# A change to a kernel

A Trainium2 kernel in raw Bass. Each change is traced through the code before it is run; then its result is given, and at the end why.

## The inputs

From the reference program:

~~~python
D_MODEL = 1024
BATCH = 1
SEQ = 256
DEPTH = 2
CHUNK = 64
MEM_LEN = 256
N_MIXERS = 2
N_A = (DEPTH + 1) // 2
N_B = DEPTH // 2
D_LRU = D_MODEL // 2
LRU_BLOCKS = 8
LRU_BLK = D_LRU // LRU_BLOCKS
CONV_WIDTH = 4
LRU_C = 8.0
FOX_HEADS = 8
FOX_HD = 64
FOX_WIDTH = FOX_HEADS * FOX_HD
Q_BLOCK = 128
XA_HEADS = 4
XA_HD = 128
XA_WIDTH = XA_HEADS * XA_HD
D_FF = 4 * D_MODEL
EPS = 1e-6
NEG_INF = -1e30
HG_HEADS = 4
HG_DIM = 128
HG_WIDTH = HG_HEADS * HG_DIM
HG_CHUNK = 64
NSA_HEADS = 8
NSA_KV_HEADS = 2
NSA_GROUP = NSA_HEADS // NSA_KV_HEADS
NSA_DIM = 64
NSA_WIDTH = NSA_HEADS * NSA_DIM
NSA_KV_WIDTH = NSA_KV_HEADS * NSA_DIM
CMP_LEN = 32
CMP_STRIDE = 16
CMP_HIDDEN = 256
SLC_LEN = 64
SLC_TOP = 16
SLC_QBLOCK = 32
WINDOW = 512
SWA_QBLOCK = 128
N_BRANCH = 3
MIX_WIDTH = HG_WIDTH + NSA_WIDTH
D_FF_2 = ((8 * D_MODEL + 3 * 256 - 1) // (3 * 256)) * 256
ROPE_THETA = 10000.0
RMS_EPS = 1e-6
NEG = -1e30
FORCED_SCORE = 1e9
IN_WIDTH = sum(IN_SPLITS)
_drawn_inputs = setup_inputs
def setup_inputs(seed=0):
    out = dict(first_inputs(seed))
    for name, value in second_inputs(seed + 1).items():
        if name != "x":
            out[name + "_2"] = value
    return out
def setup_inputs(seed=0):
    import zlib
    import numpy as np
    out = dict(_drawn_inputs(seed))
    spreads = {}
    factors = {'norm_mem': 7.459,
     'xa_q_gain': 8.0,
     'xa_k_gain': 8.0,
     'b_rgate': 31.944,
     'b_igate': 26.403,
     'fox_q_gain': 8.0,
     'fox_k_gain': 8.0,
     'hg_lb_logits_2': 28.389,
     'hg_gnorm_2': 12.535,
     'q_gain_2': 8.0,
     'k_gain_2': 8.0,
     'cmp_pe_k_2': 8.0,
     'cmp_pe_v_2': 12.547,
     'b_forget': 30.8,
     'norm_ffn_2': 6.295}
    for name, (base, spread) in spreads.items():
        noise = np.random.default_rng([zlib.crc32(name.encode()), seed]).standard_normal(out[name].shape)
        drawn = base * np.exp(spread * noise) if base else spread * noise
        out[name] = __import__('jax').numpy.asarray(drawn.astype(out[name].dtype))
    for name, factor in factors.items():
        out[name] = (out[name] * factor).astype(out[name].dtype)
    return out
~~~

## The kernel

This version passes the check below. Parts that the changes do not touch are left out, as marked.

~~~python
from contextlib import ExitStack
import concourse.bass as bass
import numpy as np
from concourse import mybir
ACT = mybir.ActivationFunctionType
ALU = mybir.AluOpType
AX = mybir.AxisListType
F32 = mybir.dt.float32
F32R = mybir.dt.float32r
U32 = mybir.dt.uint32
P = 128
T = 256
TT = T // P
D = 1024
KT = D // P
# ... lines 16 to 28 left out
NCMP = (T - 32) // 16 + 1
# ... lines 30 to 35 left out
for _n, _w in (("ident", 128), ("mask", 256), ("tri", 128), ("ones", 128), ("cos", 64), ("sin", 64), ("ccos", 32),
               ("csin", 32), ("cadd", 2 * NCMP), ("cmul", 2 * NCMP), ("hmask", 7 * 64), ("bd", 8)):
# ... lines 38 to 64 left out
        self.bank, self.turn, self.pos, self.need = bank, turn, None, None
def program(nc, a):
    ctx = ExitStack()
    with ctx:
# ... lines 69 to 76 left out
        with nc.sbuf_tensor("mixf", [P, 2 * KT * T], F32) as mixf:
# ... lines 78 to 119 left out
        bank_full = [sem(f"bank_full{i}") for i in range(8)]
        bank_free = [sem(f"bank_free{i}") for i in range(8)]
        turn_hi = sem("turn_hi")
        events = {}
        def ev(name):
            if name not in events:
                events[name] = sem("ev_" + name)
            return events[name]
        counts = {}
        def chain(eng, name, ins):
            counts[name] = counts.get(name, 0) + 1
            ins.then_inc(ev(name), 1)
            eng.wait_ge(ev(name), counts[name])
        ATTENTION = {"ma0": (4, False, True), "ma1": (4, False, True), "fa": (8, True, False),
                     "sl2": (8, True, True), "sw2": (8, True, True), "sl3": (8, True, True), "sw3": (8, True, True)}
        def steps_of(tags):
            steps = []
            for which, tag in enumerate(tags):
                H, causal, _ = ATTENTION[tag]
                i = 0
                for tt in range(TT):
                    klen = (tt + 1) * P if causal else T
                    n = BLK // klen
                    for h0 in range(0, H, n):
                        steps.append((tag, i, tt, h0, n, klen, which))
                        i += 1
            return steps
        fills = {}
        per_bank = [0] * 8
        units = []
        lo_done = []
        pool_units = []
        state = {"pos": 0, "used": 0}
        def open_fill(name, bank):
            per_bank[bank] += 1
            assert name not in fills, name
            fills[name] = Fill(bank, per_bank[bank])
            return fills[name]
        MEM = ({"xq": 3, "mk": 5, "mv": 6}, {"xq": 3, "mk": 5, "mv": 6})
        PROBS = {"ma0": 3, "fa": 0, "ma1": 0, "sl2": 6, "sw2": 6, "sl3": 6, "sw3": 6}
        TURNED = {"ma0": 5, "fa": 1, "ma1": 1, "sl2": 11, "sw2": 11, "sl3": 11, "sw3": 11}
        def ring(table, tag, i):
            return scr[:, table[tag] * SLOT + (i % 2) * BLK:table[tag] * SLOT + (i % 2 + 1) * BLK]
        def probs(tag, n):
            return ring(PROBS, tag, n)
        def turned(tag, n):
            return ring(TURNED, tag, n)
        def memT(i, which):
            return slot(((9, 1), (7, 4))[i][which], 1024)
        xflat = xn[:, :, :].rearrange("p t d -> p (t d)")
        pairs_, windows_, chid = xflat[:, 0:512], xflat[:, 512:1728], xflat[:, 0:512]
        kT_, qT_ = mixf[:, 0:1024], mixf[:, 1024:2048]
        kcr, kcx = mixf[:, 3072:3200], mixf[:, 3200:3264]
        rope_a, rope_b, nsin = mixf[:, 2048:2432], mixf[:, 2432:2816], mixf[:, 2816:2880]
        cvals, cpT, chrep = mixf[:, 2048:2560], mixf[:, 2560:2816], mixf[:, 2048:2048 + 16 * NCMP]
        AX_ = xflat[:, 1024:1536]
        identr = HT[0][:, :, :, :].rearrange("p a b c -> p (a b c)")[:, 640:768]
        maskr = HT[0][:, :, :, :].rearrange("p a b c -> p (a b c)")[:, 768:896]
        def q_pair(h):
            return qT_[:, h // 2 * T:(h // 2 + 1) * T]
        block = ctx.enter_context(nc.Block())
        @block.tensor
        def _(pe):
            def fill(name, bank):
                f = open_fill(name, bank)
                if f.turn > 1:
                    pe.wait_ge(bank_free[bank], f.turn - 1)
                return PS[bank]
            def close(name, ins):
                f = fills[name]
                ins.then_inc(bank_full[f.bank], 1)
                f.pos = state["used"] + 1 if state["pos"] else 1 - AHEAD
                f.need = state["pos"]
            def read_out(name):
                pe.wait_ge(bank_free[fills[name].bank], fills[name].turn)
            def unit(src, nk, pooled=False):
                g = state["pos"]
                units.append(src)
                state["pos"] = g + 1
                if pooled:
                    pool_units.append(g)
                    lo_done.append((pool_lo, len(pool_units)))
                else:
                    lo_done.append((split_lo, g + 1 - len(pool_units)))
                pe.wait_ge(*lo_done[g])
                w = src.shape[1] // nk
                hi = whi[:, g % NSPLIT, 0:nk * w].rearrange("p (k n) -> p k n", k=nk)
                lo = wlo[:, g % NSPLIT, 0:nk * w].rearrange("p (k n) -> p k n", k=nk)
                return g, hi, lo, w
            def products(out, xh, xl, wh, wl, first, last, begun=None):
                m = pe.matmul(out, xh, wh, start=first, stop=False)
                if begun is not None:
                    m.then_inc(unit_used, begun)
                    state["used"] += 1
                pe.matmul(out, xh, wl, start=False, stop=False)
                return pe.matmul(out, xl, wh, start=False, stop=last)
            def tok(pair):
                return lambda k, tt: (pair[0][:, k, tt * P:(tt + 1) * P], pair[1][:, k, tt * P:(tt + 1) * P])
            def linear(names, banks, srcs, nk, lhs, k0=0, kn=None, opened=True, closed=True, behind=None):
                kn = len(srcs) * nk if kn is None else kn
                outs = [PS[fills[n].bank] if not opened else fill(n, b) for n, b in zip(names, banks)]
                for i, src in enumerate(srcs):
                    g, hi, lo, w = unit(src, nk)
                    for j in range(nk):
                        k = k0 + i * nk + j
                        for tt, name in enumerate(names):
                            xh, xl = lhs(k, tt)
                            begun = 1 if j == 0 and tt == 0 and g else None
                            last = closed and k == kn - 1
# ... lines 229 to 358 left out
            def out_rows(tag, tt, lo, bank=6):
                turn(f"{tag}.{tt}", bank + tt, [xn[:, tt, lo + j * P:lo + (j + 1) * P] for j in range(4)])
            def attend(tags, specs, between, turn_banks=(6, 7), weave=None, first=None):
# ... lines 362 to 397 left out
                for n in range(len(steps) + 1):
                    if n in between:
                        between[n]()
                    if n + 1 < len(steps):
                        scores(n + 1)
                        if weave:
                            weave(n, 0)
                    if (n, 1) in between:
                        between[(n, 1)]()
                    if n < len(steps):
                        turns(n)
                        if weave:
                            weave(n, 1)
                    if (n, 2) in between:
                        between[(n, 2)]()
                    if n > 0:
                        values(n - 1)
                        if weave:
                            weave(n, 2)
# ... lines 417 to 535 left out
            def mem_rows(i, tt):
                read_out(f"ma{i}.o{tt}")
                out_rows(f"mo{i}", tt, 512)
# ... lines 539 to 586 left out
            def fox_rows():
                for tt in range(TT):
                    read_out(f"fa.o{tt}")
                    out_rows("fo", tt, 0, 0)
# ... lines 591 to 594 left out
            attend(["fa", "ma1"], {
# ... lines 596 to 598 left out
                "ma1": mem_spec(1)}, {3: lambda: mem_queries(1), 4: lambda: mem_keys(1), 5: lambda: mem_ready(1, 2),
                                      7: lambda: mem_ready(1), (8, 1): fox_rows, (9, 2): fox_out,
                                      10: lambda: (mem_rows(1, 0), next(out_left))},
                   weave=values_tile, first=lambda: next(values_left))
# ... lines 603 to 609 left out
            for L in (2, 3):
# ... lines 611 to 646 left out
                def hgrn_out(tt):
# ... lines 648 to 652 left out
                        read_out(f"lev{L}.{LEVELS}")
                    AT = slot(10, 1024).rearrange("p (t h q) -> p t h q", t=2, h=4)
                    vr = slot(4, 1024)
                    out = fill(f"ho{L}.{tt}", 7)
                    for h in range(4):
                        o = out[:, h * P:(h + 1) * P]
                        if tt == 1:
                            pe.matmul(o, AX_[:, h * P:(h + 1) * P], vr[:, h * P:(h + 1) * P], start=True, stop=False)
                        m = pe.matmul(o, AT[:, tt, h, :], vr[:, tt * BLK + h * P:tt * BLK + (h + 1) * P],
                                      start=(tt == 0), stop=True)
                    close(f"ho{L}.{tt}", m)
                def ch_turned():
                    read_out(f"ch{L}.0")
                    read_out(f"ch{L}.1")
                    turn(f"chT{L}", 3, [chid[0:2 * NCMP, j * P:(j + 1) * P] for j in range(4)])
                def cmp_keys_values():
                    pe.wait_ge(ev("chrep"), i + 1)
                    chT = sm("chT", 4 * 2 * NCMP).rearrange("p (j n) -> p j n", j=4)
                    rep_ = chrep.rearrange("p (m n) -> p m n", m=2)
                    out = fill(f"kvc{L}", 3)
                    for m_ in range(2):
                        pe.matmul(out[0:2 * NCMP, 0:64], chT[:, m_, :], w2c[:, i, 0, m_, :], start=(m_ == 0), stop=(m_ == 1))
                    for m_ in range(2):
                        mm = pe.matmul(out[0:8 * NCMP, 64:128], rep_[:, m_, :], w2c[:, i, 1, m_, :],
                                       start=(m_ == 0), stop=(m_ == 1))
                    close(f"kvc{L}", mm)
                def cmp_keys_turned():
                    pe.wait_ge(ev("kcr"), i + 1)
                    turn(f"kcT{L}", 3, [kcr[0:2 * NCMP, :]])
                def cmp_scores(tt):
                    if tt == 0:
                        read_out(f"kcT{L}")
                        fill(f"cs{L}", 3)
                    for h in range(0, 8, 2):
                        at = (tt * 8 + h) * NCMP
                        m = pe.matmul(PS[3][:, at:at + 2 * NCMP], q_pair(h)[:, tt * P:(tt + 1) * P], sm("kcT", 2 * NCMP),
                                      start=True, stop=True)
                    if tt == 1:
                        close(f"cs{L}", m)
                def cmp_probs():
                    pe.wait_ge(ev("cprobs"), i + 1)
                    turn(f"cpT{L}", 3, [sm("cp", 16 * NCMP)[:, tt * 8 * NCMP:(tt + 1) * 8 * NCMP] for tt in range(TT)])
                def cmp_out(tt):
                    if tt == 0:
                        pe.wait_ge(ev("cvals"), i + 1)
                        read_out(f"cpT{L}")
                    out = fill(f"co{L}.{tt}", (3, 7)[tt])
                    for half in range(2):
                        at = slice(half * T, (half + 1) * T)
                        m = pe.matmul(out[:, at], cpT[0:8 * NCMP, tt * P:(tt + 1) * P], cvals[0:8 * NCMP, at],
                                      start=True, stop=True)
# ... lines 704 to 710 stand in the diff
                flat = tuple(h[:, :, :, :].rearrange("p a b c -> p (a b c)") for h in HT)
                def side():
                    yield from windows_by_unit(1, flat)
                    yield from by_tile([f"hi{L}.0", f"hi{L}.1"], (0, 1), [a[w][16 + u] for u in range(4)], tok(XT))
                    yield from by_tile([f"hg{L}.0", f"hg{L}.1"], (0, 1), [a[w][20 + u] for u in range(4)], tok(XT))
                tiles_left = side()
                def weave(n, s):
                    if s < 2 and (n, s) != (0, 0):
                        next(tiles_left, None)
                def keys_turned():
                    pe.wait_ge(ev("zrow"), 2 * i + 1)
                    turn(f"zT{L}.k", 6, [slot(11, 512)[:, ty * T + tt * P:ty * T + (tt + 1) * P]
                                         for ty in range(2) for tt in range(TT)])
                def queries_turned(tt):
                    pe.wait_ge(ev("zrow"), 2 * i + 2)
                    turn(f"zT{L}.q{tt}", 7 - tt, [slot(6, 1024)[:, tt * BLK + j * P:tt * BLK + (j + 1) * P] for j in range(4)])
                names = [f"B{L}.0", f"B{L}.1"]
                block_by_token(f"A{L}", w, 2, tok(XT), [0, 1], after_norm(k), True,
                               [(names, [2, 3], [a[f"w_d{L}"][0]], 2, tok(XT), True, False)])
                linear(names, [2, 3], [a[f"w_d{L}"][1 + u] for u in range(3)], 2, tok(XT), 2, KT, opened=False,
                       behind={0: cmp_turned})
                feature_pairs(f"hf{L}", (4, 5), [a[w][u] for u in range(4)], {})
                pe.wait_ge(ev("xclo"), i + 1)
                for _ in windows_by_unit(0, flat):
                    pass
                block_of(f"nq{L}", w, 3, tok(XT), [2, 3], {1: keys_turned})
                feature_pairs(f"hq{L}", (0, 1), [a[w][4 + u] for u in range(4)],
                              {2: lambda: queries_turned(0), 3: lambda: queries_turned(1)})
                read_out(f"zT{L}.k")
                read_out(f"zT{L}.q0")
                pe.wait_ge(ev("masked"), L)
                def other_heads():
                    next(tiles_left)
                    read_out(f"zT{L}.q1")
                attend([f"sl{L}", f"sw{L}"], {
                    f"sl{L}": (64, P, q_pair,
                               lambda h: kT_[:, (h % 2) * T:(h % 2 + 1) * T],
                               lambda h, t: slot(2, 1024)[:, t * BLK + 384 + (h % 2) * 64:t * BLK + 448 + (h % 2) * 64],
                               [2, 2]),
                    f"sw{L}": (64, P, q_pair,
                               lambda h: kT_[:, (2 + h % 2) * T:(3 + h % 2) * T],
                               lambda h, t: slot(3, 1024)[:, t * BLK + 128 + (h % 2) * 64:t * BLK + 192 + (h % 2) * 64],
                               [2, 2])},
                    {(0, 1): lambda: level(0, 0), (0, 2): lambda: level(0, 1),
                     (1, 1): lambda: level(1), (2, 1): lambda: level(2),
                     (2, 2): lambda: (ch_turned(), level(3)), (3, 1): lambda: level(4), (3, 2): cmp_keys_values,
# ... lines 757 to 771 stand in the diff
        @block.sync
        def _(sp):
            sp.dma_start(x[:, 0, :], a["x"][0:P, :]).then_inc(ev("xin0"), 16)
            for g, src in enumerate(units):
                if g == 1:
                    sp.dma_start(ident, a["const"][:, 0:P]).then_inc(ev("ident"), 16)
                    sp.dma_start(x[:, 1, :], a["x"][P:T, :]).then_inc(ev("xin1"), 16)
                if g >= NRAW:
                    sp.wait_ge(*lo_done[g - NRAW])
                sp.dma_start(raw[:, g % NRAW, 0:src.shape[1]], src).then_inc(landed[g % NRAW], 16)
            for tt in range(TT):
                for nb in range(2):
                    f = fills[f"y3.{nb}.{tt}"]
                    sp.wait_ge(bank_free[f.bank], f.turn)
                sp.dma_start(a["out"][tt * P:(tt + 1) * P, :], x[:, tt, :]).then_inc(ev("stored"), 16)
            sp.wait_ge(ev("stored"), 32)
        @block.scalar
        def _(act):
            st = {"g": 0, "hi": 0}
            def splits(n):
                while st["g"] < min(n, len(units)):
                    g = st["g"]
                    w = units[g].shape[1]
                    act.wait_ge(landed[g % NRAW], 16 * (g // NRAW + 1))
                    if g >= NSPLIT:
                        act.wait_ge(unit_used, g - NSPLIT + 1)
                    act.activation(whi[:, g % NSPLIT, 0:w], raw[:, g % NRAW, 0:w], ACT.Copy).then_inc(split_hi, 1)
                    st["g"] += 1
            def full(name):
                f = fills[name]
                splits(f.pos + AHEAD)
                act.wait_ge(bank_full[f.bank], f.turn)
                return PS[f.bank]
            def free(name, ins):
                ins.then_inc(bank_free[fills[name].bank], 1)
            def copy_out(name, dst, src=None):
                ps = full(name)
                free(name, act.activation(dst, ps[:, :] if src is None else src(ps), ACT.Copy))
            def hi(name, dst, n=4, w=P, scale=1.0):
                ps = full(name)
                src = ps[:, 0:n * w].rearrange("p (k t) -> p k t", k=n)
                act.activation(dst, src, ACT.Copy, scale=scale).then_inc(turn_hi, 1)
            def mask_in(n):
                f = fills[f"n{n}.0.0"]
                act.wait_ge(bank_full[f.bank], f.turn)
                act.activation(identr, ident, ACT.Copy)
                act.activation(maskr, cst("mask", P, P), ACT.Copy).then_inc(ev("masked"), 1)
            def norm_hi(k, tt, pair):
                for h in range(2):
                    hi(f"n{k}.{tt}.{h}", pair[0][:, 4 * h:4 * h + 4, tt * P:(tt + 1) * P])
            def squares(tt, h, src):
                act.activation(xn[:, tt, h * BLK:(h + 1) * BLK], src[:, h * BLK:(h + 1) * BLK], ACT.Square, scale=D ** -0.5,
                               accum_out=sm("ssq", 4)[:, 2 * tt + h:2 * tt + h + 1]).then_inc(ev("ssq"), 1)
            def soft(tags, between):
                steps = steps_of(tags)
                base = cnt["s"]
                def exps(n):
                    tag, i, tt, h0, nh, klen, which = steps[n]
                    H, causal, scaled = ATTENTION[tag]
                    splits(fills[f"{tag}.s{i}"].pos + AHEAD)
                    act.wait_ge(ev("maxed"), base + n + 1)
                    for j in range(nh):
                        c = tt * H + h0 + j
                        src = PS[fills[f"{tag}.s{i}"].bank][:, j * klen:(j + 1) * klen]
                        kw = {"scale": sm("cq", 16)[:, c:c + 1]} if scaled else {}
                        m = act.activation(probs(tag, n)[:, j * klen:(j + 1) * klen], src, ACT.Exp,
                                           bias=sm(f"nmax{which}", 16)[:, c:c + 1],
                                           accum_out=sm(f"rsum{which}", 16)[:, c:c + 1], **kw)
                    free(f"{tag}.s{i}", m)
                exps(0)
                for n in range(len(steps)):
                    if n in between:
                        between[n]()
                    if n + 1 < len(steps):
                        exps(n + 1)
                    tag, i = steps[n][0:2]
                    copy_out(f"{tag}.t{i}", turned(tag, n))
                cnt["s"] += len(steps)
# ... lines 850 to 855 left out
            def mlp_side(L, blocks, kts, squared):
# ... lines 857 to 865 left out
                for j in range(1, blocks):
# ... lines 867 to 876 left out
                    if wide and not squared:
                        for f in range(2):
                            act.wait_ge(bank_free[fills[f"h{L}.{j}.{f}"].bank], fills[f"h{L}.{j}.{f}"].turn)
# ... lines 880 to 885 left out
                    else:
                        for f in (2, 3):
                            act.wait_ge(bank_free[fills[f"h{L}.{j}.{f}"].bank], fills[f"h{L}.{j}.{f}"].turn)
# ... lines 889 to 892 left out
            for tt in range(TT):
# ... lines 894 to 896 left out
                if tt == 0:
                    copy_out("gcol", sm("gcol", KT), lambda ps: ps[:, 0:KT])
                    act.wait_ge(bank_free[fills["gcol"].bank], fills["gcol"].turn)
# ... lines 900 to 946 left out
            act.wait_ge(bank_free[fills["rg0.1"].bank], fills["rg0.1"].turn)
# ... lines 948 to 983 left out
            soft(["ma0"], {0: mem_values_in})
            for tt in range(TT):
                hi(f"mo0.{tt}", MX[0][:, 4:8, tt * P:(tt + 1) * P])
            def norm_x(rows, lastturn, k):
                for tt in range(TT):
                    for nb in range(2):
                        f = fills[f"{rows}.{nb}.{tt}"]
                        splits(fills[f"{rows}.1.1"].pos + AHEAD if tt else f.pos + AHEAD)
                        act.wait_ge(bank_free[f.bank], f.turn)
# ... lines 993 to 1035 left out
            soft(["fa", "ma1"], {0: lambda: rows_in("xq1", squares_, slot(3, 1024), (0,)),
# ... lines 1037 to 1043 left out
            for L in (2, 3):
# ... lines 1045 to 1097 left out
                def hidden_in(kv):
                    ps = full(f"ch{L}.{kv}")
                    act.activation(chid[0:2 * NCMP, kv * 256:(kv + 1) * 256], ps[0:2 * NCMP, 0:256], ACT.Tanh,
# ... lines 1101 to 1110 left out
                def ch_in():
                    ps = full(f"chT{L}")
                    free(f"chT{L}", act.activation(
                        sm("chT", 4 * 2 * NCMP).rearrange("p (j n) -> p j n", j=4),
                        ps[:, :].rearrange("p (j n) -> p j n", j=4)[:, :, 0:2 * NCMP], ACT.Copy, scale=0.5))
# ... lines 1116 to 1118 left out
                def cmp_exps():
                    act.wait_ge(ev("cd"), i + 1)
                    act.activation(sm("cp", 16 * NCMP), sm("cp", 16 * NCMP), ACT.Exp).then_inc(ev("cexp"), 1)
                def cmp_in():
                    ps = full(f"kvc{L}")
                    act.activation(sm("kc", 64)[0:2 * NCMP, :], ps[0:2 * NCMP, 0:64], ACT.Copy)
                    free(f"kvc{L}", act.activation(sm("vc", 64)[0:8 * NCMP, :], ps[0:8 * NCMP, 64:128], ACT.Copy))
                def hgrn_in(tt):
                    ps = full(f"ho{L}.{tt}")
                    act.activation(slot(8, 1024)[:, tt * BLK:(tt + 1) * BLK], ps[:, :], ACT.Square).then_inc(ev("hosq"), 1)
                    copy_out(f"ho{L}.{tt}", slot(9, 1024)[:, tt * BLK:(tt + 1) * BLK])
                def gates_in():
                    for tt in range(TT):
                        ps = full(f"hg{L}.{tt}")
                        act.activation(slot(5, 1024)[:, tt * BLK:(tt + 1) * BLK], ps[:, :], ACT.Tanh,
                                       scale=0.5).then_inc(ev("hgt"), 1)
                def rows_hi(n, tt):
                    if n == "hr":
                        hi(f"hr{L}.{tt}", MX[0][:, 0:4, tt * P:(tt + 1) * P], scale=sm("gncol", 2)[:, i:i + 1])
                    else:
                        hi(f"nr{L}.{tt}", MX[0][:, 4:8, tt * P:(tt + 1) * P])
                soft([f"sl{L}", f"sw{L}"],
                     {2: lambda: hidden_in(1), 3: ch_in, 4: cmp_in,
                      6: lambda: (values_in(),
                                  copy_out(f"kcT{L}", sm("kcT", 2 * NCMP), lambda ps: ps[:, 0:2 * NCMP])),
                      8: lambda: (hgrn_in(0), cmp_exps()), 9: lambda: hgrn_in(1),
                      10: lambda: (copy_out(f"cpT{L}", cpT[0:8 * NCMP, :], lambda ps: ps[0:8 * NCMP, 0:T]), gates_in())})
                for n in ("hr", "nr"):
# ... lines 1147 to 1152 left out
        def _(pool):
# ... lines 1154 to 1186 left out
            def taken(name):
                pool.wait_ge(bank_free[fills[name].bank], fills[name].turn)
# ... lines 1189 to 1225 left out
            for L in (2, 3):
# ... lines 1227 to 1235 left out
                def cmp_key_rows():
                    n30 = 2 * NCMP
# ... lines 1238 to 1263 left out
        def _(dve):
# ... lines 1265 to 1275 left out
            def full(name, further=NSPLIT):
                f = fills[name]
                splits(min(f.pos + AHEAD, f.need + further))
                dve.wait_ge(bank_full[f.bank], f.turn)
                return PS[f.bank]
            def free(name, ins, wait=False):
                ins.then_inc(bank_free[fills[name].bank], 1)
                if wait:
                    dve.wait_ge(bank_free[fills[name].bank], fills[name].turn)
# ... lines 1285 to 1331 left out
            def soft(tags, between, slowly=False):
                steps = steps_of(tags)
                for n, (tag, i, tt, h0, nh, klen, which) in enumerate(steps):
                    H, causal, scaled = ATTENTION[tag]
                    ps = full(f"{tag}.s{i}", 0 if n or slowly else NSPLIT)
                    c = tt * H + h0
                    mx = sm("mx", 16)[:, c:c + nh]
                    nm = sm(f"nmax{which}", 16)[:, c:c + nh]
                    m = dve.tensor_reduce(mx if scaled else nm, ps[:, 0:nh * klen].rearrange("p (h k) -> p h k", h=nh),
                                          AX.X, ALU.max, negate=True)
                    if scaled:
                        chain(dve, "v_chain", m)
                        m = dve.tensor_tensor(nm, mx, sm("cq", 16)[:, c:c + nh], ALU.mult)
                    m.then_inc(ev("maxed"), 1)
                    st["cap"] = fills[f"{steps[n + 1][0]}.s{steps[n + 1][1]}"].pos + AHEAD if n + 1 < len(steps) else len(units)
                    if n in between:
                        between[n]()
                    f = fills[f"{tag}.s{i}"]
                    splits(min(f.pos + AHEAD, f.need + n + 1) if slowly else f.pos + AHEAD)
                    st["cap"] = len(units)
            def weights_of(tags, tag, tt, gate=None):
# ... lines 1353 to 1356 left out
                dve.wait_ge(bank_free[f.bank], f.turn)
# ... lines 1358 to 1380 left out
            def mlp_side(L, blocks, kts, squared, acts):
# ... lines 1382 to 1399 left out
                for j in range(1, blocks):
# ... lines 1401 to 1416 left out
                    else:
# ... lines 1418 to 1422 left out
                        for f in range(2):
                            dve.wait_ge(bank_free[fills[f"h{L}.{j}.{2 + f}"].bank], fills[f"h{L}.{j}.{2 + f}"].turn)
# ... lines 1425 to 1442 left out
            for tt in range(TT):
                norm_rows(0, tt, x[:, tt, :])
                dve.wait_ge(bank_free[fills["gcol"].bank], fills["gcol"].turn)
# ... lines 1446 to 1501 left out
            dve.wait_ge(bank_free[fills["rg1.1"].bank], fills["rg1.1"].turn)
            dve.wait_ge(bank_free[fills["rg1.0"].bank], fills["rg1.0"].turn)
# ... lines 1504 to 1538 left out
            soft(["ma0"], {1: second_gains, 3: lambda: rows_out(["ma0"], "ma0", 0, xn[:, 0, 512:1024])}, True)
# ... lines 1540 to 1581 left out
            dve.wait_ge(bank_free[fills["mk1.1"].bank], fills["mk1.1"].turn)
# ... lines 1583 to 1586 left out
            soft(x1, {2: lambda: fox_sums(6, sm("cq", 16)[:, 0:8], squares_, P, P ** -0.5), 3: lambda: fox_rows(0), 5: lambda: dve.wait_ge(ev("frstd"), 6),
# ... lines 1588 to 1595 left out
            for L in (2, 3):
# ... lines 1597 to 1613 left out
                n30 = 2 * NCMP
                def freed(name):
                    splits(fills[name].pos + AHEAD)
                    dve.wait_ge(bank_free[fills[name].bank], fills[name].turn)
# ... lines 1618 to 1621 left out
                freed(f"cT{L}")
# ... lines 1623 to 1625 left out
                for kv in range(2):
                    dst = W[:, kv, 0:512].rearrange("p (j c) -> p j c", j=16)[:, :, 0:n30].rearrange("p j (g n) -> p j g n", g=2)
                    pe_ = cg(f"pe{L}", 16 * kv, 16)
                    for half in range(2):
                        at = slice(8 * half, 8 * half + 8)
                        src = kk[:, kv, :, 8 * half:8 * half + 8 * NCMP].rearrange("p g (n j) -> p j g n", j=8)
                        m = dve.tensor_tensor(dst[:, at], src, bc(bc(pe_[:, at], 2, 2), 3, NCMP), ALU.add)
# ... lines 1633 to 1640 left out
                for tt in range(TT):
                    freed(f"B{L}.{tt}")
# ... lines 1643 to 1665 left out
                def decays():
                    for b in range(2):
                        freed(f"hf{L}.{b}")
# ... lines 1669 to 1673 left out
                def queries():
                    for b in range(2):
                        ps = full(f"hq{L}.{b}")
                        dve.wait_ge(ev("hqt"), 2 * i + b + 1)
                        q = Q[:, b * BLK:(b + 1) * BLK]
                        free(f"hq{L}.{b}", dve.scalar_tensor_tensor(q, q, 1.0, ps[:, :], ALU.add, ALU.mult), True)
                AT = slot(10, 1024).rearrange("p (g q) -> p g q", g=8)
                def take(l):
                    ps = full(f"lev{L}.{l}", 0)
                    f = fills[f"lev{L}.{l - 1}" if l > 1 else f"lev{L}.0.1"]
                    dve.wait_ge(bank_free[f.bank], f.turn)
# ... lines 1685 to 1692 left out
                def diagonal(tt):
                    ps = full(f"lev{L}.0.{tt}")
                    free(f"lev{L}.0.{tt}", dve.tensor_tensor(
                        AT[:, 4 * tt:4 * tt + 4, :], ps[:, :].rearrange("p (h q) -> p h q", h=4),
                        bc(ident, 1, 4), ALU.mult))
                def advance(l):
                    if l == 1:
                        dve.tensor_tensor(QF, Q, F, ALU.mult).then_inc(ev("xlev"), 1)
                        return
                    f = fills[f"lev{L}.{l - 1}"]
                    splits(f.need)
                    dve.wait_ge(bank_full[f.bank], f.turn)
                    if l <= LEVELS:
                        m_ = 1 << (l - 2)
                        v = lambda t: t.rearrange("p (n two m) -> p n two m", two=2, m=m_)
                        G = decay_of[l - 1].rearrange("p (n two) -> p n two", two=2)
                        if l > 2:
                            dve.wait_ge(ev("decay_of"), (LEVELS - 2) * i + l - 2)
                        dve.tensor_tensor(v(KS)[:, :, 0, :], v(KS)[:, :, 0, :], bc(G[:, :, 1], 2, m_), ALU.mult)
                        dve.tensor_tensor(v(QF)[:, :, 1, :], v(QF)[:, :, 1, :], bc(G[:, :, 0], 2, m_),
                                          ALU.mult).then_inc(ev("xlev"), 1)
                    take(l - 1)
                    if l < LEVELS:
                        dve.tensor_tensor(decay_of[l], G[:, :, 0], G[:, :, 1], ALU.mult).then_inc(ev("decay_of"), 1)
                    splits(f.pos + AHEAD)
                def ch_silu(kv):
                    ps = full(f"ch{L}.{kv}")
                    dve.wait_ge(ev("cht"), 2 * i + kv + 1)
                    c_ = chid[0:n30, kv * 256:(kv + 1) * 256]
                    free(f"ch{L}.{kv}", dve.scalar_tensor_tensor(c_, c_, 1.0, ps[0:n30, 0:256], ALU.add, ALU.mult))
                def cmp_values():
                    freed(f"chT{L}")
                    chT = sm("chT", 4 * n30).rearrange("p (j g n) -> p j g n", j=4, g=2)
                    rep_ = chrep.rearrange("p (m r g n) -> p m r g n", m=2, g=2, r=4)
                    for m_ in range(2):
                        m = dve.tensor_copy(rep_[:, m_], bc(chT[:, 2 + m_], 1, 4))
                    m.then_inc(ev("chrep"), 1)
                def key_sums():
                    splits(fills[f"kvc{L}"].pos + AHEAD)
                    dve.wait_ge(ev("kcsq"), i + 1)
                    step(dve.tensor_reduce(sm("rkc", 1)[0:n30, :], sm("kct", 64)[0:n30, :], AX.X, ALU.add))
                    means(sm("rkc", 1)[0:n30, :], 64).then_inc(ev("kcsum"), 1)
                n120 = 8 * NCMP
                def cmp_values_in():
                    freed(f"kvc{L}")
                    dve.tensor_tensor(by_groups(cvals[0:n120, :]), bc(bc(sm("vc", 64)[0:n120, :], 1, 4), 1, 2),
                                      bc(cst("bd")[0:n120, :].rearrange("p (r g) -> p g r", r=4), 3, 64),
                                      ALU.mult).then_inc(ev("cvals"), 1)
                cp = sm("cp", 16 * NCMP)
                cth = cp.rearrange("p (t h n) -> p t h n", t=2, h=8)
                cv = cp.rearrange("p (h n) -> p h n", n=NCMP)
                def cmp_scores():
                    ps = full(f"cs{L}")
                    free(f"cs{L}", dve.tensor_tensor(cth, ps[:, 0:2 * n120].rearrange("p (t h n) -> p t h n", t=2, h=8),
                                                     bc(cst("cadd").rearrange("p (t n) -> p t n", t=2), 2, 8), ALU.add), True)
                    m16 = sm("cmax", 16)
                    step(dve.tensor_reduce(m16, cv, AX.X, ALU.max))
                    step(dve.tensor_tensor(cv, cv, bc(m16, 2, NCMP), ALU.subtract))
                    dve.tensor_tensor(cv, cv, bc(sm("cq", 16), 2, NCMP), ALU.mult).then_inc(ev("cd"), 1)
                ng = sm("ng", 48).rearrange("p (t h b) -> p t h b", t=2, b=3)
                ng0 = sm("ng", 48).rearrange("p (c b) -> p c b", b=3)[:, :, 0]
                def cmp_probs():
                    dve.wait_ge(ev("cexp"), i + 1)
                    m16 = sm("cinv", 16)
                    step(dve.tensor_reduce(m16, cv, AX.X, ALU.add))
                    step(dve.reciprocal(m16, m16))
                    step(dve.tensor_tensor(m16, m16, ng0, ALU.mult))
                    step(dve.tensor_tensor(cth, cth, bc(cst("cmul").rearrange("p (t n) -> p t n", t=2), 2, 8), ALU.mult))
                    dve.tensor_tensor(cv, cv, bc(m16, 2, NCMP), ALU.mult).then_inc(ev("cprobs"), 1)
# ... lines 1762 to 1768 stand in the diff
                        hgrn_rows(tt)
                def hgrn_sums(tt):
                    splits(fills[f"ho{L}.{tt}"].pos + AHEAD)
                    dve.wait_ge(ev("hosq"), 2 * i + tt + 1)
                    m = dve.tensor_reduce(sm("rho", 8)[:, 4 * tt:4 * tt + 4],
                                          slot(8, 1024)[:, tt * BLK:(tt + 1) * BLK].rearrange("p (h d) -> p h d", h=4),
                                          AX.X, ALU.add)
                    step(m)
                    if tt == 1:
# ... lines 1778 to 1784 stand in the diff
                        m = dve.scalar_tensor_tensor(xn[:, tt, h * P:(h + 1) * P], ho[:, at],
                                                     sm("rho", 8)[:, 4 * tt + h:4 * tt + h + 1], sg[:, at],
                                                     ALU.mult, ALU.mult)
                    m.then_inc(ev("hrow"), 1)
                tags = [f"sl{L}", f"sw{L}"]
                def branch(b, tt):
                    tag = tags[b - 1]
                    ps = full(f"{tag}.o{tt}")
                    r = weights_of(tags, tag, tt, ng[:, tt, :, b])
                    dst = xn[:, tt, 512:1024]
                    t_ = dst if b == 1 else hrow[:, tt, :]
                    free(f"{tag}.o{tt}", dve.tensor_tensor(by_groups(t_), by_pairs(ps[:, :]),
                                                           bc(r.rearrange("p (r g) -> p g r", r=4), 3, 64), ALU.mult), True)
                    if b == 2:
                        m = dve.tensor_tensor(dst, dst, t_, ALU.add)
                        if tt == 0:
                            step(m)
                        else:
                            m.then_inc(ev("nrow"), 1)
                def cmp_add(tt):
                    ps = full(f"co{L}.{tt}")
                    dst = xn[:, tt, 512:1024]
                    free(f"co{L}.{tt}", dve.tensor_tensor(dst, ps[:, :], dst, ALU.add), True)
                def rows_lo(n, tt):
                    if n == "hr":
                        lo(f"hr{L}.{tt}", MX, lambda t: t[:, 0:4, tt * P:(tt + 1) * P], scale=sm("gncol", 2)[:, i:i + 1])
                    else:
                        lo(f"nr{L}.{tt}", MX, lambda t: t[:, 4:8, tt * P:(tt + 1) * P])
                decays()
                ch_silu(0)
                freed(f"nq{L}.0")
                freed(f"nq{L}.1")
                dve.wait_ge(ev("sqq"), 2 * (i + 1))
                step(dve.tensor_reduce(sm("cq", 16), hq(16, 64), AX.X, ALU.add))
                means(sm("cq", 16), 64, 0.125).then_inc(ev("qsum"), 1)
                q_, Zq, Tq = heads(slot(4, 1024)), heads(slot(6, 1024)), heads(slot(5, 1024))
                dve.tensor_tensor(Zq, q_, bc(Ra[:, 0], 2, 8), ALU.mult)
# ... lines 1822 to 1830 stand in the diff
                            5: lambda: (key_sums(), advance(6), advance(7)),
                            6: lambda: (cmp_values_in(), advance(8)),
                            7: lambda: (advance(9), branch(1, 1)),
# ... lines 1834 to 1842 stand in the diff
                norm_x(f"out{L}", k + 1)
                mlp_side(L, FFN_BLOCKS, 2, False, acts)
            for tt in range(TT):
                residual("y3", tt)
def _units(w, nk):
    k, n = w.shape
    b = min(n, BLK)
    return np.ascontiguousarray(
        w.reshape(k // (nk * P), nk, P, n // b, b).transpose(3, 0, 2, 1, 4).reshape(-1, P, nk * b))
def _constants():
    c = np.zeros((P, NCONST), np.float32)
    def put(name, v):
        at, w = CONST[name]
        v = np.asarray(v, np.float32).reshape(len(v), -1)
        c[:v.shape[0], at:at + w] = v
    s, t = np.arange(P)[:, None], np.arange(P)[None, :]
    put("ident", s == t)
    put("mask", np.concatenate([np.zeros((P, P)), np.where(t <= s, 0.0, NEG)], 1))
    put("tri", s <= t)
    put("ones", np.ones((P, P)))
    half = 32
    freqs = (np.float32(10000.0) ** (-np.arange(half, dtype=np.float32) / np.float32(half))).astype(np.float32)
    def angles(pos):
        return (pos.astype(np.float32)[:, None] * freqs[None, :]).astype(np.float32)
    ang = angles(np.arange(T)).reshape(TT, P, half).transpose(1, 0, 2)
    put("cos", np.cos(ang).reshape(P, -1))
    put("sin", np.sin(ang).reshape(P, -1))
    cend = np.arange(NCMP) * 16 + 31
    put("ccos", np.cos(angles(np.tile(cend, 2))))
    put("csin", np.sin(angles(np.tile(cend, 2))))
    seen = (cend[None, None, :] <= np.arange(T).reshape(TT, P, 1)).transpose(1, 0, 2)
    put("cadd", np.where(seen, 0.0, NEG))
    put("cmul", seen)
    lev = np.zeros((P, 7, 64))
    for l in range(7):
        m = 1 << l
        k, q = np.arange(P)[:, None], np.arange(64)[None, :]
        lev[:, l] = (k // (2 * m) == q // m) & (k % (2 * m) < m)
    put("hmask", lev)
    put("bd", (np.arange(8 * NCMP)[:, None] // NCMP) == np.arange(8)[None, :])
    return c
def kernel(**inputs):
    import numpy as _np
    import concourse.bacc as _bacc
    from concourse import mybir as _mybir
    from concourse.bass_utils import run_bass_kernel_spmd as _run
    v = {n: _np.asarray(t) for n, t in inputs.items()}
    cat = _np.concatenate
    arr = {"x": v["x"][0], "mem": v["mem"][0], "const": _constants()}
    arr["gains"] = cat([v["norm_mix"][0:1], v["norm_mem"][0:1], v["norm_mlp"][0:1], v["norm_mix"][1:2], v["norm_mem"][1:2],
                        v["norm_mlp"][1:2], v["norm_mix_2"][0:1], v["norm_ffn_2"][0:1], v["norm_mix_2"][1:2],
# ... lines 1894 to 1921 left out
    for L in (2, 3):
# ... lines 1923 to 1943 left out
~~~

## The check

Each version is built for the chip and then run in the instruction-level simulator with its race detector on. The run must end, and the outputs must be finite and agree with the reference within bounds. A version can fail by a data race, a semaphore race, a deadlock, NaN or inf, wrong values, a read of memory that it has not written, or a refusal by the build. The simulator fills memory that was never written with NaN and refuses most reads of bytes that still belong to an earlier tile.

## Change 1, to the kernel above

~~~diff
--- before.py
+++ after.py
@@ -704,7 +704,7 @@
                     close(f"co{L}.{tt}", m)
                 def hgrn_rows(tt):
                     pe.wait_ge(ev("hrow"), 2 * i + tt + 1)
-                    out_rows(f"hr{L}", tt, 0)
+                    out_rows(f"hr{L}", tt, 0, 4)
                 def hgrn_read():
                     for tt in range(TT):
                         read_out(f"hr{L}.{tt}")
@@ -757,15 +757,15 @@
                      (4, 1): lambda: level(5), (4, 2): lambda: level(6), (5, 1): lambda: level(7), (5, 2): cmp_keys_turned,
                      (6, 1): lambda: level(8), 7: lambda: hgrn_out(0),
                      (7, 1): lambda: cmp_scores(0), (7, 2): lambda: cmp_scores(1), (8, 1): lambda: hgrn_out(1),
-                     (9, 1): cmp_probs, (10, 1): lambda: cmp_out(0), (10, 2): lambda: cmp_out(1),
-                     12: lambda: hgrn_rows(0)}, (6, 6), weave, other_heads)
+                     (9, 1): cmp_probs, (11, 1): lambda: cmp_out(0), (11, 2): lambda: hgrn_rows(0),
+                     12: lambda: hgrn_rows(1)}, (6, 6), weave, other_heads)
                 def last_rows(tt):
                     if tt == 0:
                         read_out(f"co{L}.0")
                     else:
                         pe.wait_ge(ev("nrow"), i + 1)
                     out_rows(f"nr{L}", tt, 512)
-                hgrn_rows(1)
+                cmp_out(1)
                 hgrn_read()
                 out_proj(L, f"w_o{L}", k + 1, last_rows, f"nr{L}")
                 mlp(L, f"w_m{L}", f"w_n{L}", FFN_BLOCKS, 2, False, k + 1)
@@ -1762,7 +1762,7 @@
                 sg, ho = slot(5, 1024), slot(9, 1024)
                 def gates():
                     for tt in range(TT):
-                        ps = full(f"hg{L}.{tt}")
+                        ps = full(f"hg{L}.{tt}", 0)
                         dve.wait_ge(ev("hgt"), 2 * i + tt + 1)
                         g_ = sg[:, tt * BLK:(tt + 1) * BLK]
                         free(f"hg{L}.{tt}", dve.scalar_tensor_tensor(g_, g_, 1.0, ps[:, :], ALU.add, ALU.mult), True)
@@ -1778,7 +1778,7 @@
                         means(sm("rho", 8), P, 0.5).then_inc(ev("hosum"), 1)
                 def hgrn_rows(tt):
                     if tt == 0:
-                        freed(f"ho{L}.1")
+                        dve.wait_ge(bank_free[fills[f"ho{L}.1"].bank], fills[f"ho{L}.1"].turn)
                         dve.wait_ge(ev("horstd"), i + 1)
                     for h in range(4):
                         at = slice(tt * BLK + h * P, tt * BLK + (h + 1) * P)
@@ -1822,9 +1822,8 @@
                 dve.tensor_tensor(Tq[:, :, :, 0:32], q_[:, :, :, 32:64], bc(Rb[:, 0, :, 0:32], 2, 8), ALU.mult)
                 step(dve.tensor_tensor(Tq[:, :, :, 32:64], q_[:, :, :, 0:32], bc(Rb[:, 0, :, 32:64], 2, 8), ALU.mult))
                 dve.tensor_tensor(slot(6, 1024), slot(6, 1024), slot(5, 1024), ALU.add).then_inc(ev("zrow"), 1)
-                queries()
                 dve.wait_ge(ev("qrstd"), i + 1)
-                soft(tags, {0: lambda: advance(1), 1: lambda: (diagonal(0), diagonal(1)),
+                soft(tags, {0: lambda: (queries(), advance(1)), 1: lambda: (diagonal(0), diagonal(1)),
                             2: lambda: (advance(2), ch_silu(1)),
                             3: lambda: (advance(3), advance(4), branch(1, 0), cmp_values()),
                             4: lambda: advance(5),
@@ -1834,9 +1833,11 @@
                             8: cmp_scores,
                             9: lambda: (cmp_probs(), branch(2, 0), hgrn_sums(0)),
                             10: lambda: hgrn_sums(1),
-                            11: lambda: (gates(), cmp_add(0), cmp_add(1))})
+                            11: gates})
                 for tt in range(TT):
                     rows_lo("hr", tt)
+                for tt in range(TT):
+                    cmp_add(tt)
                 branch(2, 1)
                 for tt in range(TT):
                     rows_lo("nr", tt)
~~~

### Trace

1. The hunks, in order.
   - PE `hgrn_rows`: the turns `hr{L}.tt` move from banks 6, 7 to banks 4, 5.
   - PE `attend` table: `cmp_out(0)` moves from (10, 1) to (11, 1), `hgrn_rows(0)` from 12 to (11, 2), and `hgrn_rows(1)` from after `attend` to 12. `cmp_out(1)` (bank 7; reads `cpT`, `cvals`) leaves (10, 2) and now follows `attend`.
   - DVE `gates`: `full(hg, 0)` splits fewer units.
   - DVE `hgrn_rows`: a plain wait on `bank_free` of `ho{L}.1` replaces `freed`.
   - DVE `queries()`: moves behind the `qrstd` wait, into soft step 0.
   - DVE `cmp_add(0)`, `cmp_add(1)`: move from soft step 11 to after both `rows_lo("hr", tt)`.

2. Trip count. Each tag has H = 8 and is causal. For tt = 0, klen is 128 and n = 4, giving 2 steps. For tt = 1, klen is 256 and n = 2, giving 4 steps. Two tags make 12 steps, 0 to 11, and PE's loop runs n = 0 to 12. The tail on PE is now (11, 1) `co.0`, `turns(11)`, (11, 2) `hr.0`, `values(10)`, n = 12 `hr.1`, `values(11)`, `cmp_out(1)`, `hgrn_read`.

3. Do banks 4 and 5 collide with an earlier user? `out_rows` goes through `turn`, whose body is left out. `fill` itself has `pe.wait_ge(bank_free[bank], f.turn - 1)`. The score banks are not printed, but score tiles are freed by `exps` after `maxed`, and `exps(11)` needs nothing later from PE. `hf` in banks 4, 5 is freed in `decays`. The reader side is ACT `hi` with `turn_hi`, then DVE `lo`. The printed waits show no conflict.

4. Can `hgrn_rows(0)` at (11, 2) hang? It needs `hrow >= 2i + 1`. DVE raises it in `gates` at step 11, after `s11`, which PE emitted at n = 10. `gates` waits `hgt`, which ACT raises at its step 10 from the `hg` banks. ACT runs that before `exps(11)`, and PE's `turns(11)` needs `exps(11)`, so the tiles must be closed by weave (10, 1), as in the old order. No new cycle appears.

5. Does `full(hg, 0)` starve PE of weight splits? `f.need` is `state["pos"]` at the close, so every unit that `hg` uses is included. From there to `out_proj` the printed PE work has no `unit` call. The plain wait on `ho{L}.1` follows `hgrn_sums(1)`, which already ran `splits(fills["ho.1"].pos + AHEAD)` and waited for `hosq`. Closed.

6. Does moving `queries()` hang? It frees `hq` in banks 0, 1, and DVE now reaches it after `full("sl.s0")`. PE must then close `s0` without those banks. The tiles `hi` and `hg` hold banks 0, 1 across weave calls interleaved with scores, so scores use others. `full("s0", NSPLIT)` splits at least what `s0` needs, `hq`'s units included. The producer of `qrstd` and the window bank are in left-out lines, so no fault is shown there. `advance(1)` comes after `free(..., True)`, whose wait completes Q before `QF` reads it.

7. Does `cmp_add` still compose its sum properly? `dst = xn[:, tt, 512:1024]`. `branch(1, tt)` has written it by step 7 and `branch(2, 0)` added at step 9. `cmp_add` adds afterwards and `branch(2, 1)` last. PE's `last_rows(0)` reads out `co.0` and `last_rows(1)` waits `nrow`. Addition order changes only rounding. Closed.

8. Which memory does `cmp_out(1)` read, and how long must it live? It reads `cpT[0:8 * NCMP, 128:256]` and `cvals`. From `cvals, cpT, chrep = mixf[:, 2048:2560], mixf[:, 2560:2816], ...`, these are columns 2688 to 2815 and 2048 to 2559 of `mixf`, on 8 · 15 = 120 partitions.

9. Who writes those columns next? `mixf` has `2 * KT * T` = 2 · 8 · 256 = 4096 columns, exactly two planes of [8, 256]. `MX` is a pair whose planes are indexed `MX[0][:, 4:8, tt * P:(tt + 1) * P]`, that is [P, 8, 256]. The line defining `MX` is left out, but the name and size of `mixf` fit that pair: `MX[0]` at 0:2048, `MX[1]` at 2048:4096. The low part, `rows_lo("hr", tt)`, takes `t[:, 0:4, tt * P:(tt + 1) * P]`. In `MX[1]` this is columns 2048 + 256k + 128tt, 128 wide, for k = 0 to 3. With k = 0, 1 both trips cover `cvals`; k = 2, tt = 1 covers 2688 to 2815, exactly `cpT`'s second half.

10. What ordered the two before? In the old DVE order `cmp_add(1)` ran `full("co{L}.1")`, waiting on `bank_full[7]`, before any `rows_lo("hr", ...)`. So the matmuls on `cvals` and `cpT` had completed before DVE overwrote the columns. The change places `cmp_add` after `rows_lo`, so that wait no longer precedes the writes.

11. Does another semaphore close it? `rows_lo("hr", 0)` needs `hr.0` turned, closed at (11, 2). `rows_lo("hr", 1)` needs `hr.1`, closed at n = 12. Both PE closes precede `values(11)` and `cmp_out(1)`. PE's matmuls complete in program order, as the Trainium skill states on its tensor-engine page, so `hr`'s `bank_full` covers `co.0`, issued earlier, but says nothing of `co.1`, issued later. On PE, `cmp_out(1)` for tt = 1 has only `fill` of bank 7, which waits for earlier users of that bank, not for DVE's low parts. `hgrn_read`, which waits for those parts, comes after it. Neither direction is ordered: DVE may overwrite `cvals` while or before PE reads it.

12. Does ACT's `hi` for `hr` hit a live reader too? It writes `MX[0][:, 0:4]`, by the same layout `kT_`, last read by score step 11, before `hr.0` closes. That one is ordered.

13. Weighing. The waits examined show no cycle, and the bank moves are guarded by `fill`. The finding is DVE writes of `MX[1][:, 0:4]` against PE reads of `cvals` and `cpT` in `cmp_out(1)`, with no semaphore between; it first arises at L = 2. It rests on `MX` lying over `mixf`, which its size and naming support. The race detector should report it on any schedule. Should PE lose the race, values would be wrong as well. The forecast is a data race.

Verdict before the run: it fails with a data race (chance of passing: 9 in 100).

### Result

The version failed with a data race.

~~~text
RaceCondition: Single-core race (core 0)
WRITE(MX_lo) without proper synchronization with prior op READ(mixf) which is PE instruction #3774, but this WRITE is only synchronized with PE instructions through #3761.
Prior Instruction I-4532 :  PE Matmult wait:S[bank_free7]>=58 out=[dt.float32@ps7_set:[[512, 128], [1, 256]]] in=[dt.float32@mixf_set+2048:[[4096, 120], [1, 256]], dt.float32@mixf_set+2688:[[4096, 120], [1, 128]]] start_tensor_calc=True stop_tensor_calc=True tile_size=(128, 128) tile_position=(0, 0) 
Current Instruction I-12992 : DVE TensorScalarPtr wait:S[turn_hi]>=53 out=[dt.float32r@MX_lo_set:[[2048, 128], [256, 4], [1, 128]]] in=[dt.float32@ps4_set:[[512, 128], [1, 512]], dt.float32@small_set+849:[[1330, 128], [1, 1]], dt.float32@MX_hi_set:[[2048, 128], [256, 4], [1, 128]]] op0=AluOpType.mult reverse0=False op1=AluOpType.subtract reverse1=False apply_transpose=False is_tensor_scalar_addr=False is_scalar_tensor_tensor=True is_tensor_tensor_scan=False negate_second_output=False  update:S[bank_free4]++1
~~~

## Trying a fix

Steps 9 to 11 found it: I-4532 is `cmp_out(1)` reading `mixf` at 2048 and 2688; I-12992 is `rows_lo("hr", 0)` writing `MX_lo` from `ps4`, ordered only through PE #3761, before #3774. DVE must wait for `co{L}.1`; that keeps every moved line.

~~~diff
--- before.py
+++ after.py
@@ -1835,4 +1835,5 @@
                             10: lambda: hgrn_sums(1),
                             11: gates})
+                dve.wait_ge(bank_full[fills[f"co{L}.1"].bank], fills[f"co{L}.1"].turn)
                 for tt in range(TT):
                     rows_lo("hr", tt)
~~~

The close of `co{L}.1` follows all its matmuls, so its `bank_full` orders both reads before both low writes. PE reaches it without DVE's low parts: `hgrn_read` comes later, and bank 7 was freed by ACT's copy of `ho{L}.1`. The increment cannot be overtaken, as only `cmp_add(1)` frees that bank. The remaining risk is a second fault in the later `cmp_add`, the moved queries or left-out waits after `attend`. Chance of passing: 85 in 100.

The patched version passed the check.

The run confirms that one DVE wait on `bank_full` of `co{L}.1` removes the reported race and that the other moves pass with it; the patched version was not run on a chip. It is a cure: each matmul of `cmp_out(1)` ends before either low part is written. It gives up the overlap of `rows_lo("hr", tt)` with those matmuls. Issuing `cmp_out(1)` on PE before the `hr` turns is another place, untried.

## Why change 1 failed

The message shows the missing order, and a skill page gives the rule: engines are ordered only by semaphores. Two things protected these lines before: `cmp_add(1)` waited for the `co{L}.1` matmuls through `full`, and PE issued `cmp_out(1)` before the `hr` turns, so the wait on `turn_hi` covered it too. Either one alone orders the reads before the low writes; the change removed both. A chip would be exposed, since the Trainium skill calls unsynchronised access to one memory a real hazard; not run there.

The trace in hindsight. Step 11 decided it, with steps 8 to 10 supplying the columns and the lost wait.

Step 3 is false in "`hf` in banks 4, 5 is freed in `decays`": `decays` calls `freed`, which runs `splits` and then waits on `bank_free` without raising it; the line that frees is not printed. Step 7's "Addition order changes only rounding" suggests a reordering, but each row keeps its order: row 0 adds `branch(2, 0)` then `cmp_add`, row 1 `cmp_add` then `branch(2, 1)`.

Step 9 inferred that `MX` lies over `mixf`; the message settles that `MX_lo` and `mixf` overlap. Steps 3, 4 and 6 rested partly on left-out bodies; the patched version keeps those moves and passes.

To carry over. When a consumer such as `cmp_add` is moved later on its engine, or a reader such as `cmp_out(1)` is moved behind the work whose signal covered it, check which writes relied on that wait or signal for a cross-engine read, including writes through another name over the same bytes, as `MX_lo` over `mixf`.
